# A change to a kernel

A Trainium2 kernel in Tile. Each change is traced through the code before it is run; then its result is given, and at the end why.

## The inputs

From the reference program:

~~~python
D_MODEL = 1024
BATCH = 1
SEQ = 512
DEPTH = 1
D_MIX = 2 * D_MODEL
SSD_INNER = D_MIX // 2
SSD_HEAD_DIM = 64
SSD_HEADS = SSD_INNER // SSD_HEAD_DIM
SSD_GROUPS = 2
SSD_HEADS_PER_GROUP = SSD_HEADS // SSD_GROUPS
SSD_STATE = 128
CONV_WIDTH = 4
CONV_DIM = SSD_INNER + 2 * SSD_GROUPS * SSD_STATE
CHUNK = 128
POOL_WINDOWS = (2, 4, 8, 16)
POOL_WIDTH = D_MIX - SSD_INNER
POOL_GROUP_DIM = POOL_WIDTH // len(POOL_WINDOWS)
IN_PROJ_DIM = SSD_INNER + CONV_DIM + SSD_HEADS + POOL_WIDTH
MEM_LEN = 256
XATTN_HEADS = 4
XATTN_HEAD_DIM = D_MODEL // XATTN_HEADS
D_FF = int(math.ceil((8 * D_MODEL / 3) / 256) * 256)
EPS = 1e-6
kernel_name = "hybrid_ssd_pool_xattn_block"
_drawn_inputs = setup_inputs
def setup_inputs(seed: int = 0) -> dict:
    key = jax.random.key(seed)
    ks = iter(jax.random.split(key, 32))
    f32 = jnp.float32
    def nrm(shape, fan_in):
        return jax.random.normal(next(ks), shape, f32) * (fan_in ** -0.5)
    def gain(shape):
        return 1.0 + 0.02 * jax.random.normal(next(ks), shape, f32)
    L = DEPTH
    x = jax.random.normal(next(ks), (BATCH, SEQ, D_MODEL), f32)
    mem = jax.random.normal(next(ks), (BATCH, MEM_LEN, D_MODEL), f32)
    dt0 = jnp.exp(jax.random.uniform(next(ks), (L, SSD_HEADS), f32, math.log(1e-3), math.log(1e-1)))
    dt_bias = dt0 + jnp.log(-jnp.expm1(-dt0))
    a_log = jnp.log(jax.random.uniform(next(ks), (L, SSD_HEADS), f32, 1.0, 16.0))
    return {
        "x": x,
        "mem": mem,
        "mix_norm": gain((L, D_MODEL)),
        "w_in": nrm((L, D_MODEL, IN_PROJ_DIM), D_MODEL),
        "conv_w": nrm((L, CONV_WIDTH, CONV_DIM), CONV_WIDTH),
        "conv_b": 0.02 * jax.random.normal(next(ks), (L, CONV_DIM), f32),
        "dt_bias": dt_bias,
        "a_log": a_log,
        "d_skip": gain((L, SSD_HEADS)),
        "ssd_norm": gain((L, SSD_INNER)),
        "pool_w": nrm((L, len(POOL_WINDOWS), POOL_GROUP_DIM, POOL_GROUP_DIM), POOL_GROUP_DIM),
        "pool_scale": gain((L, POOL_WIDTH)),
        "w_out_mix": nrm((L, D_MIX, D_MODEL), D_MIX),
        "xattn_norm": gain((L, D_MODEL)),
        "mem_norm": gain((L, D_MODEL)),
        "w_q": nrm((L, D_MODEL, D_MODEL), D_MODEL),
        "w_kv": nrm((L, D_MODEL, 2 * D_MODEL), D_MODEL),
        "w_o": nrm((L, D_MODEL, D_MODEL), D_MODEL),
        "ffn_norm": gain((L, D_MODEL)),
        "w_gate_up": nrm((L, D_MODEL, 2 * D_FF), D_MODEL),
        "w_down": nrm((L, D_FF, D_MODEL), D_FF),
        "final_norm": gain((D_MODEL,)),
    }
def setup_inputs(seed=0):
    import zlib
    import numpy as np
    out = dict(_drawn_inputs(seed))
    spreads = {}
    factors = {'mix_norm': 2.97,
     'conv_b': 3.505,
     'd_skip': 188.158,
     'ssd_norm': 5.442,
     'pool_scale': 5.763,
     'xattn_norm': 8.0,
     'mem_norm': 8.0,
     'ffn_norm': 5.067,
     'final_norm': 20.563}
    for name, (base, spread) in spreads.items():
        noise = np.random.default_rng([zlib.crc32(name.encode()), seed]).standard_normal(out[name].shape)
        drawn = base * np.exp(spread * noise) if base else spread * noise
        out[name] = __import__('jax').numpy.asarray(drawn.astype(out[name].dtype))
    for name, factor in factors.items():
        out[name] = (out[name] * factor).astype(out[name].dtype)
    return out
~~~

## The kernel

This version passes the check below. Parts that the changes do not touch are left out, as marked.

~~~python
from contextlib import ExitStack
import concourse.bass as bass
import concourse.tile as tile
from concourse import mybir
from concourse._compat import with_exitstack
F32 = mybir.dt.float32
F32R = mybir.dt.float32r
AF = mybir.ActivationFunctionType
ALU = mybir.AluOpType
AX = mybir.AxisListType
P = 128
S = 512
DM = 1024
KT = DM // P
NC = 4
# ... lines 16 to 24 left out
CHUNKS = [("g", b, ks, 512) for b in range(5) for ks in ((0, 1), (2, 3))] + [("g", 5, (0, 1, 2, 3), 256)]
# ... lines 26 to 30 left out
SPEC = [
# ... lines 32 to 46 left out
    "U:5.1", "U:5.2 Y:4.0", "U:5.5", "U:5.6 Y:4.1", "U:5.3", "U:5.7", "U:5.4 G",
# ... lines 48 to 50 left out
def hybrid_block(ctx: ExitStack, tc: tile.TileContext, a: dict, out: bass.AP,
# ... lines 52 to 54 left out
    wraw = ctx.enter_context(tc.tile_pool(name="wraw", bufs=wb[0]))
    whi_p = ctx.enter_context(tc.tile_pool(name="whi", bufs=wb[1]))
# ... lines 57 to 65 left out
    def T(base, dt=F32, n=512):
        return act.tile([P, n], dt, tag="a", name=nm("t_" + base))
    def PS(base):
        return psum.tile([P, 512], F32, tag="ps", name=nm(base))
# ... lines 70 to 73 left out
    def col(i, rows=None):
        return vec[:, i:i + 1] if rows is None else vec[rows, i:i + 1]
# ... lines 76 to 80 left out
    nc.vector.memset(ones, 1.0 / DM)
# ... lines 82 to 95 left out
        nc.tensor.matmul(ps, whi, xhi, start=start, stop=False)
        nc.tensor.matmul(ps, whi, xlo, start=False, stop=False)
        nc.tensor.matmul(ps, wlo, xhi, start=False, stop=stop)
    def proj(ps, w, xs, n=P):
# ... lines 100 to 104 left out
    def split_into(hi, lo, src, scale=None):
        if scale is None:
            nc.scalar.copy(hi, src)
            nc.vector.tensor_tensor(out=lo, in0=src, in1=hi.bitcast(F32), op=ALU.subtract)
        else:
            nc.scalar.activation(hi, src, AF.Identity, scale=scale)
            nc.vector.scalar_tensor_tensor(out=lo, in0=src, scalar=scale, in1=hi.bitcast(F32),
                                           op0=ALU.mult, op1=ALU.subtract)
    def split(base, src, scale=None, n=512):
        hi, lo = T(base + "h", F32R, n), T(base + "l", F32R, n)
        split_into(hi, lo, src, scale)
        return hi, lo
    units = {}
    ready = {}
    def add_unit(key, ap, n):
        units[key] = (ap, n)
    def load_strassen(key):
# ... lines 122 to 134 left out
        elif f == 2:
            sw[c, 2] = plain("12", "m2")
        elif f == 4:
            sw[c, 4] = plain("22")
        elif f == 7 or f == 5 and (c, 5) not in sw:
            sw[c, f] = plain("21")
            nc.gpsimd.dma_start(sw[c, f][:, :n], quad("11" if f == 7 else "22"), accum_op=ALU.add)
        ready[key] = None
    def load_unit(key):
# ... lines 144 to 148 left out
        ready[key] = raw
    def split_unit(key):
        n = units[key][1]
        raw = ready[key]
        if key[0] == "s":
            c, f = key[1:]
            if f == 6 and (c, 6) not in sw:
                sw[c, 6] = sw.pop((c, 1))
                nc.vector.tensor_tensor(out=sw[c, 6][:, :n], in0=sw[c, 6][:, :n], in1=sw[c, 5][:, :n], op=ALU.add)
                yield
            if f == 3:
                sw[c, 3] = sw.pop((c, 2))
                add = nc.vector.tensor_tensor(out=sw[c, 3][:, :n], in0=sw[c, 3][:, :n], in1=sw[c, 6][:, :n], op=ALU.add)
                if sw[c, "drained"] is not None:
                    after(add, sw[c, "drained"])
# ... lines 164 to 167 left out
        if key[0] == "s" and f == (6 if CHUNKS[c][0] == "d" else 5):
            sw[c, "drained"] = st["first rest"] if f == 6 else st.get("drained")
        nc.scalar.copy(hi[:, :n], raw[:, :n])
        yield
        nc.vector.tensor_tensor(out=lo[:, :n], in0=raw[:, :n], in1=hi.bitcast(F32)[:, :n], op=ALU.subtract)
        ready[key] = (hi, lo)
        if key[0] == "s" and f == 2 and CHUNKS[c][:2] != ("g", 5):
# ... lines 175 to 177 left out
            nc.gpsimd.dma_start(sw[c, 6][:, :n], sw[c, 5][:, :n], accum_op=ALU.add)
        yield
    def after(later, earlier):
        tc.add_manual_dep(later.ins, earlier.ins.name,
                          mybir.DependencyInfo(mybir.DependencyClass.NoSync, mybir.DependencyReason.DATA),
                          reason="order on one engine")
# ... lines 184 to 189 left out
    def splits(dsts, names, srcs, scale=None):
        out_ = []
        for (b, n), src in zip(names, srcs):
            hi = T(b + "h", F32R, n)
            if scale is None:
                nc.scalar.copy(hi, src)
            else:
                nc.scalar.activation(hi, src, AF.Identity, scale=scale)
            out_.append(hi)
        yield
        for key, (b, n), src, hi in zip(dsts, names, srcs, out_):
            lo = T(b + "l", F32R, n)
            if scale is None:
                nc.vector.tensor_tensor(out=lo, in0=src, in1=hi.bitcast(F32), op=ALU.subtract)
            else:
                nc.vector.scalar_tensor_tensor(out=lo, in0=src, scalar=scale, in1=hi.bitcast(F32),
                                               op0=ALU.mult, op1=ALU.subtract)
# ... lines 207 to 216 left out
    for c, (_, _, pairs, width) in enumerate(CHUNKS):
        for f in (1, 2, 3, 4, 5, 6, 7):
            add_unit(("s", c, f), None, len(pairs) * width)
    sw = {}
    st = {}
# ... lines 222 to 225 left out
    def slot(*items):
        slots.append([i for i in items if i is not None])
    count = {}
    class Rms:
        def __init__(self, base, acc, n=512, o=0, parts=True):
            self.base, self.acc, self.n, self.o, self.parts = base, acc, n, o, parts
        def split(self, full=KT):
            n = self.n
            assert count[self.acc] == full, "the sum of squares is not complete"
            self.src = src = st[self.acc][:, self.o:self.o + n]
            if self.parts:
                hi, lo = T(self.base + "h", F32R, n), T(self.base + "l", F32R, n)
                last = nc.scalar.copy(hi, src)
                self.src = [hi, lo]
            else:
                last = st[self.acc, "sq"]
            self.pre = nc.scalar.preload_act_table_set("natural_log_exp_and_others")
            after(self.pre, last)
            yield
            if self.parts:
                nc.vector.tensor_tensor(out=lo, in0=src, in1=hi.bitcast(F32), op=ALU.subtract)
# ... lines 247 to 254 left out
        def post(self):
            n, base, ps = self.n, self.base, self.ps
            y = T(base + "y", n=n)
            ln = nc.scalar.activation(y, ps[:, :n], AF.Ln, bias=eps)
            after(ln, self.pre)
            nc.scalar.activation(y, y, AF.Exp, scale=-0.5)
            yield
            t = T(base + "t", n=n)
            nc.vector.scalar_tensor_tensor(out=t, in0=ps[:, :n], scalar=eps, in1=y, op0=ALU.add, op1=ALU.mult)
            nc.vector.scalar_tensor_tensor(out=t, in0=t, scalar=-0.5, in1=y, op0=ALU.mult, op1=ALU.mult)
            nc.vector.scalar_tensor_tensor(out=t, in0=t, scalar=1.5, in1=y, op0=ALU.add, op1=ALU.mult)
            st[base,] = t
    def sq_acc(name, src, n=512):
        count[name] = count.get(name, 0) + 1
        if count[name] == 1:
            st[name] = T(name, n=n)
            nc.scalar.activation(st[name], src, AF.Square)
        else:
            sq = T("sq", n=n)
            st[name, "sq"] = nc.scalar.activation(sq, src, AF.Square)
            nc.vector.tensor_tensor(out=st[name], in0=st[name], in1=sq, op=ALU.add)
# ... lines 276 to 281 left out
        it.ps = PS(name)
        return it.ps
    rms1 = Rms("r1", "xacc", parts=False)
    def i_start(its):
        it = Item(keys=["dt"] + [k for i in its[1:] for k in i.keys])
        def prep():
            xt = {}
            for kind, i in [(t[0], int(t[1])) for t in start.split()]:
# ... lines 290 to 292 left out
                elif kind == "w":
                    load_unit(it.keys[i])
                elif kind in "hH":
                    ap, n = units[it.keys[i]]
                    if kind == "h":
                        ready[it.keys[i]] = wraw.tile([P, 1024], F32, tag="raw", name=nm("raw"))
                    c = slice(0, n // 2) if kind == "h" else slice(n // 2, n)
                    nc.sync.dma_start(ready[it.keys[i]][:, c], ap[:, c])
# ... lines 301 to 303 left out
            for kind, i in [(t[0], int(t[1])) for t in start.split()]:
                if kind == "x":
                    st["xg"][i] = split("xg", xt[i], col(V_MIX + i))
                elif kind == "w":
                    drain(split_unit(it.keys[i]))
                elif kind in "hH":
                    n = units[it.keys[i]][1]
                    if kind == "h":
                        raws[i] = ready[it.keys[i]]
                        ready[it.keys[i]] = (whi_p.tile([P, 1024], F32R, tag="hi", name=nm("whi")),
                                             wlo_p.tile([P, 1024], F32R, tag="lo", name=nm("wlo")))
                    c = slice(0, n // 2) if kind == "h" else slice(n // 2, n)
                    hi, lo = ready[it.keys[i]]
                    split_into(hi[:, c], lo[:, c], raws[i][:, c])
                elif kind == "q":
                    sq_acc("xacc", xt[i])
                elif kind == "r":
# ... lines 321 to 323 left out
        def mm():
# ... lines 325 to 329 left out
            for t in smm.split():
# ... lines 331 to 336 left out
                whi, wlo = ready[it.keys[u]]
                mm3(pss[u][0:n, :], whi[:, k * n:(k + 1) * n], wlo[:, k * n:(k + 1) * n],
                    st["xg"][k][0], st["xg"][k][1], k == 0, k == KT - 1)
        it.prep, it.mm = prep, mm
        return it
    def i_norm(*ks):
        def prep():
# ... lines 344 to 353 left out
            if KT - 1 in ks:
                st["decb"], dl = st["decay"]
                nc.scalar.activation(st["decb"], dl, AF.Exp)
        return Item(prep=prep)
    def i_dt():
        it = Item()
        def post():
# ... lines 361 to 363 left out
            R = slice(0, 96)
# ... lines 365 to 369 left out
            nc.vector.tensor_scalar(out=xr[R], in0=xr[R], scalar1=bias, scalar2=0.0, op0=ALU.add, op1=ALU.max)
            e = T("dte")
            nc.scalar.activation(e[R], ax[R], AF.Exp, scale=-1.0)
            na = SM("na", [P, 1])
            nc.scalar.activation(na[R], col(V_ALOG, R), AF.Exp)
            yield
            u = T("dtu")
            nc.vector.tensor_scalar(out=u[R], in0=e[R], scalar1=1.0, scalar2=None, op0=ALU.add)
# ... lines 378 to 380 left out
            nc.vector.scalar_tensor_tensor(out=e[R], in0=u[R], scalar=1.0, in1=e[R],
                                           op0=ALU.subtract, op1=ALU.subtract)
            nc.vector.tensor_tensor(out=l[R], in0=l[R], in1=e[R], op=ALU.subtract)
            dt = T("dt")
            nc.vector.tensor_tensor(out=dt[R], in0=l[R], in1=xr[R], op=ALU.add)
# ... lines 386 to 388 left out
            nc.vector.tensor_tensor_scan(acs[R], smask[R], adt[R], 0.0, ALU.mult, ALU.add)
            d_acs = dram.tile([H, S], F32, name="d_acs")
            d_last = dram.tile([H, NC], F32, name="d_last")
            last = SM("last", [P, NC])
            nc.vector.tensor_copy(last[R], acs[R].rearrange("p (c l) -> p c l", l=P)[:, :, P - 1])
            nc.sync.dma_start(d_acs, acs[32:48, :])
            nc.sync.dma_start(d_last, last[32:48, :])
# ... lines 396 to 404 left out
            for c in range(NC):
                cs = slice(c * P, (c + 1) * P)
                nc.scalar.activation(ex[64:96, cs], acs[64:96, cs], AF.Exp, scale=-1.0,
                                     bias=last[64:96, c:c + 1])
# ... lines 409 to 411 left out
        it.post = post
        return it
    def i_tok():
        it = Item()
# ... lines 416 to 424 left out
        it.mm, it.post = mm, post
        return it
    def i_xbc(i):
        m = XBC_ORDER[i]
        g = i // 6
        it = Item(keys=[("xbc", i)])
        def mm():
            proj(hold(it, "xbc"), ready[("xbc", i)], st["xg" if i < raw_n else "u"])
        def post():
# ... lines 434 to 436 left out
            nc.scalar.activation(y, xr, AF.Identity, scale=col(V_CW + 3 * 12 + m), bias=col(V_CB + m))
            yield
            for s in (1, 2, 3):
                nc.vector.scalar_tensor_tensor(out=y[:, s:], in0=xr[:, :S - s],
                                               scalar=col(V_CW + (3 - s) * 12 + m),
                                               in1=y[:, s:], op0=ALU.mult, op1=ALU.add)
# ... lines 443 to 446 left out
            elif i % 6 == 1:
# ... lines 448 to 451 left out
        it.mm, it.post = mm, post
        return it
    def i_btm(g):
        it = Item()
        def mm():
            pt = hold(it, "btm")
            for c in range(NC):
                cs = slice(c * P, (c + 1) * P)
                nc.tensor.transpose(pt[:, cs], st["Bf", g][:, cs], ident)
        def post():
            yield from splits([("Bt", g)], [("btm", 512)], [it.ps])
        it.mm, it.post = mm, post
        return it
    def i_cb(g):
        it = Item()
        def mm():
# ... lines 468 to 470 left out
            for c in range(NC):
                cs = slice(c * P, (c + 1) * P)
                mm3(ps[:, cs], bh[:, cs], bl[:, cs], ch[:, cs], cl[:, cs], True, True)
# ... lines 474 to 479 left out
        it.mm, it.post = mm, post
        return it
    def i_tokens(g, c):
        it = Item()
        cs = slice(c * P, (c + 1) * P)
        def mm():
            pt = hold(it, "xst")
            for i in range(4):
                nc.tensor.transpose(pt[:, i * P:(i + 1) * P], st["xs", 4 * g + i][:, cs], ident)
# ... lines 489 to 500 left out
        it.mm, it.post = mm, post
        return it
    def i_states(g, c):
        it = Item()
        cs = slice(c * P, (c + 1) * P)
        def mm():
            bh, bl = st["Bt", g]
            xh, xl = st["xd", g, c]
            mm3(hold(it, "st"), bh[:, cs], bl[:, cs], xh, xl, True, True)
        def post():
# ... lines 511 to 513 left out
            else:
# ... lines 515 to 517 left out
                nc.vector.tensor_tensor(out=f, in0=f, in1=it.ps, op=ALU.add)
# ... lines 519 to 521 left out
        it.mm, it.post = mm, post
        return it
    def load_abc(j):
        ts_ = []
        for q in range(2):
            t = T("abc")
            nc.sync.dma_start(t, st["d_acs"][2 * j + q:2 * j + q + 1, :].broadcast_to([P, S]))
            ts_.append(t)
# ... lines 530 to 533 left out
        st["abc", j] = ts_
        st["E", j] = E
    def i_pair(j, load=None):
        g, i = j // 4, j % 4
        it = Item()
        js = slice(i * P, (i + 1) * P)
        def prep():
            tok = st["tok"]
            if load is not None:
# ... lines 543 to 547 left out
            for q in range(2):
# ... lines 549 to 552 left out
                for c in range(NC):
                    cs = slice(c * P, (c + 1) * P)
                    if q in dact:
                        nc.scalar.activation(D[:, cs], abc[:, cs], AF.Relu, scale=-1.0,
                                             bias=tok[:, c, 32 + h:33 + h])
                    else:
                        nc.vector.tensor_scalar(out=D[:, cs], in0=abc[:, cs], scalar1=tok[:, c, 32 + h:33 + h],
                                                scalar2=0.0, op0=ALU.subtract, op1=ALU.min)
            yield
            nc.scalar.activation(E, E, AF.Exp)
            for q in range(2):
                nc.scalar.activation(Ds[q], Ds[q], AF.Exp, scale=-1.0 if q in dact else 1.0)
# ... lines 565 to 572 left out
            for q in range(2):
                nc.vector.tensor_tensor(out=ml[:, :, q, :], in0=Mv[q], in1=mh.bitcast(F32)[:, :, q, :],
                                        op=ALU.subtract)
                yield
            it.mh, it.ml, it.E = mh, ml, E
        def mm():
# ... lines 579 to 581 left out
            for c in range(1, NC):
                ph, pl = st["pr", g, c]
                cs = slice(c * P, (c + 1) * P)
                mm3(it.po[:, (c - 1) * P:c * P], ph[:, js], pl[:, js], ch[:, cs], cl[:, cs], True, True)
            it.pd = psum.tile([P, 1024], F32, tag="pd", name=nm("pd"), bufs=1)
            for c in range(NC):
                xh, xl = st["xc", g, c]
                mm3(it.pd[:, c * 256:(c + 1) * 256], xh[:, js], xl[:, js],
                    mh[:, c].rearrange("p q l -> p (q l)"), ml[:, c].rearrange("p q l -> p (q l)"), True, True)
        def post():
            y = T("y")
            xs = st["xs", j]
            for q in range(2):
                rows = slice(64 * q, 64 * q + 64)
                nc.vector.scalar_tensor_tensor(
                    out=y[rows].rearrange("p (c l) -> p c l", l=P),
                    in0=xs[rows].rearrange("p (c l) -> p c l", l=P),
                    scalar=col(V_DSK + j, rows),
                    in1=it.pd[rows].rearrange("p (c q l) -> p c q l", q=2, l=P)[:, :, q, :],
                    op0=ALU.mult, op1=ALU.add)
                yield
            nc.vector.tensor_tensor(out=it.E, in0=it.po[:, 0:384], in1=it.E, op=ALU.mult)
            nc.vector.tensor_tensor(out=y[:, P:], in0=y[:, P:], in1=it.E, op=ALU.add)
            st["y", j] = y
        it.prep, it.mm, it.post = prep, mm, post
        return it
    def i_z(j):
        it = Item(keys=[("z", j)])
        def mm():
            proj(hold(it, "z"), ready[("z", j)], st["u"])
# ... lines 612 to 615 left out
        it.mm, it.post = mm, post
# ... lines 617 to 629 left out
    def i_v(m):
        it = Item(keys=[("v", m)])
        def mm():
            proj(hold(it, "v"), ready[("v", m)], st["u"])
        def post():
# ... lines 635 to 637 left out
            if w == 2:
                nc.scalar.activation(v, it.ps, AF.Copy, scale=0.5)
                yield
                nc.vector.tensor_tensor(out=d[:, 1:], in0=v[:, :S - 1], in1=v[:, 1:], op=ALU.subtract)
                nc.vector.memset(d[:, 0:1], 0.0)
            else:
# ... lines 644 to 646 left out
                nc.vector.tensor_tensor_scan(sm[:, :w], v[:, :w], zeros[:, :w], 0.0, ALU.add, ALU.add)
                nc.vector.tensor_tensor_scan(sm[:, w:], v[:, w:], v[:, :S - w], sm[:, w - 1:w], ALU.add, ALU.subtract)
                nc.vector.tensor_tensor(out=d[:, :w - 1], in0=sm[:, :w - 1], in1=vec[:, V_RC:V_RC + w - 1],
                                        op=ALU.mult)
                nc.vector.tensor_tensor(out=d[:, :w - 1], in0=d[:, :w - 1], in1=v[:, :w - 1], op=ALU.subtract)
                nc.vector.scalar_tensor_tensor(out=d[:, w - 1:], in0=sm[:, w - 1:], scalar=1.0 / w,
                                               in1=v[:, w - 1:], op0=ALU.mult, op1=ALU.subtract)
            yield
            yield from splits([("pd", m)], [("pd", 512)], [d])
        it.mm, it.post = mm, post
        return it
    def i_pool(g):
        it = Item(keys=[("pw", g // 2)] if g % 2 == 0 else [])
        def mm():
            wh, wl = ready[("pw", g // 2)]
            it.ps = []
            for dt in range(2):
                ps = PS("po")
                it.ps.append(ps)
                for kt in range(2):
                    o = (g % 2) * 512 + kt * 256 + dt * P
                    xh, xl = st["pd", 2 * g + kt]
                    mm3(ps, wh[:, o:o + P], wl[:, o:o + P], xh, xl, kt == 0, kt == 1)
# ... lines 670 to 674 left out
        it.mm, it.post = mm, post
        return it
    def i_op(m):
        it = Item(keys=[("op", m)])
# ... lines 679 to 681 left out
        def mm():
            proj(hold(it, "op"), ready[("op", m)], [st["pg", k] for k in range(8)])
        def post():
            nc.vector.tensor_tensor(out=it.x, in0=it.x, in1=it.ps, op=ALU.add)
            st["hp", m] = it.x
        it.prep, it.mm, it.post = prep, mm, post
# ... lines 688 to 691 left out
    def i_os(m):
        it = Item(keys=[("os", m)])
        def mm():
            proj(hold(it, "os"), ready[("os", m)], [st["yg", k] for k in range(8)])
        def post():
            t = mul("ot", it.ps, st["ry",])
            h = st["hp", m]
            nc.vector.tensor_tensor(out=h, in0=h, in1=t, op=ALU.add)
# ... lines 700 to 704 left out
        it.mm, it.post = mm, post
# ... lines 706 to 718 left out
        it = Item()
# ... lines 720 to 731 left out
        it.mm, it.post = rmsm.mm, post
# ... lines 733 to 735 left out
    def mem_forms(i, even, odd):
        a_, b_ = slice(0, P), slice(P, MEM)
        w = T("vx")
        w5, w7, w6, w4 = [w[:, P * n:P * n + P] for n in range(4)]
        nc.vector.tensor_tensor(out=w5, in0=even[:, a_], in1=even[:, b_], op=ALU.subtract)
        nc.vector.tensor_tensor(out=w7, in0=odd[:, b_], in1=even[:, b_], op=ALU.subtract)
        nc.vector.scalar_tensor_tensor(out=w6, in0=w5, scalar=-1.0, in1=odd[:, b_], op0=ALU.mult, op1=ALU.subtract)
        nc.vector.scalar_tensor_tensor(out=w4, in0=w6, scalar=-1.0, in1=odd[:, a_], op0=ALU.mult, op1=ALU.subtract)
        yield
        hi, lo = split("vx", w)
        for n, f in enumerate((5, 7, 6, 4)):
            st["X", "mn", f, i] = hi[:, P * n:P * n + P], lo[:, P * n:P * n + P]
        for f, k, o in ((1, 0, a_), (2, 1, a_), (3, 1, b_)):
            st["X", "mn", f, i] = tuple(t[:, o] for t in st["mn"][2 * i + k])
    def i_k(h):
        it = Item(keys=[("k", 2 * h), ("k", 2 * h + 1)])
        def mm():
            it.ps = [PS("k") for _ in range(2)]
            for d in range(2):
                wh, wl = ready[("k", 2 * h + d)]
                for k in range(KT):
                    ws = slice(k * P, (k + 1) * P)
                    both = st["mn both"][k]
                    nc.tensor.matmul(it.ps[d], wh[:, ws], both, start=k == 0, stop=False, skip_group_check=True)
                    nc.tensor.matmul(it.ps[d][:, 0:MEM], wl[:, ws], both[:, 0:MEM], start=False, stop=k == KT - 1,
                                     skip_group_check=True)
        def post():
            t, u = T("kr"), T("kf")
            for d in range(2):
                ds_ = slice(d * MEM, (d + 1) * MEM)
                nc.scalar.copy(t[:, ds_], it.ps[d][:, MEM:])
                nc.vector.tensor_tensor(out=u[:, ds_], in0=it.ps[d][:, 0:MEM], in1=t[:, ds_], op=ALU.add)
            yield
            yield from splits([("kT", h)], [("kT", 512)], [u])
        it.mm, it.post = mm, post
        return it
    def i_v2(f):
        it, _, _ = product("v", 0, f, None)
        def post():
# ... lines 775 to 778 left out
            elif f in (2, 3):
                t = st["v", 1 if f == 2 else 6]
                nc.vector.tensor_tensor(out=t, in0=t, in1=ps, op=ALU.add)
                yield from splits([("V", int(f == 3), 0)], [("V", 512)], [t])
            elif f == 7:
                t = st["v", 5]
                nc.vector.scalar_tensor_tensor(out=t, in0=t, scalar=-1.0, in1=ps, op0=ALU.mult, op1=ALU.subtract)
                yield from splits([("V", 1, 1)], [("V", 512)], [t])
            else:
                t = T("vu")
                nc.scalar.activation(t, ps, AF.Copy, scale=-1.0)
                yield from splits([("V", 0, 1)], [("V", 512)], [t])
            yield
        it.post = post
        return it
    def i_q(m):
        it = Item(keys=[("q", m)])
        def mm():
            proj(hold(it, "q"), ready[("q", m)], [st["hg", k] for k in range(8)])
        def post():
            yield from splits([("q", m)], [("q", 512)], [it.ps])
        it.mm, it.post = mm, post
        return it
    def i_r2t():
        it = Item()
# ... lines 804 to 812 left out
        it.mm, it.post = mm, post
        return it
    def i_score(h):
        it = Item()
        def mm():
            kh, kl = st["kT", h]
            it.ps = []
            for b in range(2):
                ps = PS("sc")
                it.ps.append(ps)
                for c in (2 * b, 2 * b + 1):
                    cs = slice(c * P, (c + 1) * P)
                    for d in range(2):
                        qh, ql = st["q", 2 * h + d]
                        ds_ = slice(d * MEM, (d + 1) * MEM)
                        mm3(ps[:, (c % 2) * MEM:(c % 2) * MEM + MEM], qh[:, cs], ql[:, cs],
                            kh[:, ds_], kl[:, ds_], d == 0, d == 1)
        def post():
# ... lines 831 to 833 left out
            for b in range(2):
                pv = it.ps[b].rearrange("p (c m) -> p c m", m=MEM)
                mx = SM("mx", [P, 2])
                nc.vector.tensor_reduce(out=mx, in_=pv, axis=AX.X, op=ALU.max)
                nb = SM("nb", [P, 2])
                nc.vector.scalar_tensor_tensor(out=nb, in0=mx, scalar=-1.0, in1=sc[:, 2 * b:2 * b + 2],
                                               op0=ALU.mult, op1=ALU.mult)
                ssum = SM("ssum", [P, 2])
                p = T("p")
                for ci in range(2):
                    nc.scalar.activation(p[:, ci * MEM:(ci + 1) * MEM], pv[:, ci, :], AF.Exp,
                                         scale=sc[:, 2 * b + ci:2 * b + ci + 1], bias=nb[:, ci:ci + 1],
                                         accum_out=ssum[:, ci:ci + 1])
                yield
                rs = SM("rs", [P, 2])
                nc.vector.reciprocal(rs, ssum)
                for ci in range(2):
                    nc.vector.tensor_scalar(out=p[:, ci * MEM:(ci + 1) * MEM], in0=p[:, ci * MEM:(ci + 1) * MEM],
                                            scalar1=rs[:, ci:ci + 1], scalar2=None, op0=ALU.mult)
                st["p", h].append(p)
        it.mm, it.post = mm, post
        return it
    def i_ptr(h):
        it = Item()
        def mm():
            it.ps = [PS("pT") for _ in range(2)]
            for mt in range(2):
                for c in range(NC):
                    o = (c % 2) * MEM + mt * P
                    nc.tensor.transpose(it.ps[mt][:, c * P:(c + 1) * P], st["p", h][c // 2][:, o:o + P], ident)
        def post():
            yield from splits([("P", h, mt) for mt in range(2)], [("P", 512)] * 2, it.ps)
        it.mm, it.post = mm, post
        return it
    def i_pv(h):
        it = Item()
        def mm():
            it.ps = []
            for d in range(2):
                ps = PS("o")
                it.ps.append(ps)
                o = (h % 2) * 256 + d * P
                for mt in range(2):
                    vh, vl = st["V", mt, h // 2]
                    xh, xl = st["P", h, mt]
                    mm3(ps, vh[:, o:o + P], vl[:, o:o + P], xh, xl, mt == 0, mt == 1)
        def post():
            yield from splits([("o", 2 * h + d) for d in range(2)], [("o", 512)] * 2, it.ps)
        it.mm, it.post = mm, post
        return it
    def i_o(m):
        it = Item(keys=[("o", m)])
        def mm():
            proj(hold(it, "wo"), ready[("o", m)], [st["o", k] for k in range(8)])
        def post():
            h = st["h1", m]
            nc.vector.tensor_tensor(out=h, in0=h, in1=it.ps, op=ALU.add)
            yield
            i, c = m // 2, m % 2
            if c == 0:
                st["F", i] = T("fa"), T("fb")
            for k in range(2):
                nc.scalar.activation(st["F", i][k][:, 256 * c:256 * c + 256], h[:, 256 * k:256 * k + 256],
                                     AF.Identity, scale=col(V_FFN + m))
            yield
            if c == 1:
                yield from forms("fg", i, *st["F", i])
        it.mm, it.post = mm, post
        return it
    BANK = {1: "A", 6: "A", 7: "A", 4: "A", 5: "B", 3: "B", 2: "C"}
    def product(stage, block, f, part):
        x = {"g": "fg", "d": "ff", "v": "mn"}[stage]
        tts = 1 if stage == "v" else 2
        chunks = [c for c, ch in enumerate(CHUNKS) if ch[0] == stage and ch[1] == block]
        pairs = [(c, i, n) for c in chunks for n, i in enumerate(CHUNKS[c][2])]
        width = CHUNKS[chunks[0]][3]
        begins, ends = part in (None, 0), part in (None, 1, 3)
        if part is not None:
            one = chunks[min(part, 1)]
            pairs = [p for p in pairs if p[0] == one]
            if part >= 2:
# ... lines 915 to 920 stand in the diff
                if bank == ("v", "A"):
                    st["vAB"] = psum.tile([P, 1024], F32, tag="pd", name=nm("vAB"), bufs=1)
                    st[bank] = [st["vAB"][:, 0:512]]
                elif bank == ("v", "B"):
                    st[bank] = [st["vAB"][:, 512:1024]]
                else:
                    st[bank] = [PS(stage + BANK[f]) for _ in range(tts)]
# ... lines 928 to 942 stand in the diff
        it, ends, width = product("g", b, f, part)
        def add(base, tt, k):
            g = st[base, tt][:, :width]
            st["drained"] = nc.vector.tensor_tensor(out=g, in0=g, in1=it.ps[tt], op=ALU.add)
            return g
        def gate(g, c):
            st["silu"] = nc.scalar.activation(g, g, AF.Silu, scale=st["r3",][:, c:c + 1])
        def post():
            if f in (1, 6, 5):
                for tt in range(2):
                    t = st["up"[f == 5] + str(f), tt] = T("gu")
                    nc.scalar.copy(t[:, :width], it.ps[tt])
            elif f in (2, 3):
                base, k = ("u1", 0) if f == 2 else ("u6", 1)
                gs = [add(base, tt, k) for tt in range(2)]
                yield
                yield from need("r3")
                for tt in range(2):
                    gate(gs[tt], 2 * k + tt)
                    st["gate", k, tt] = st[base, tt]
            elif f == 7:
                us = [add("p5", tt, 1) for tt in range(2)]
                yield
                for tt in range(2):
                    nc.vector.scalar_tensor_tensor(out=us[tt], in0=us[tt], scalar=st["nr3",][:, 2 + tt:3 + tt],
                                                   in1=st["gate", 1, tt][:, :width], op0=ALU.mult, op1=ALU.mult)
                    st["fft", b, 1, tt] = st["p5", tt]
            else:
                for tt in range(2):
                    g = st["gate", 0, tt][:, :width]
                    st["drained"] = nc.vector.scalar_tensor_tensor(
                        out=g, in0=it.ps[tt], scalar=st["nr3",][:, tt:tt + 1], in1=g, op0=ALU.mult, op1=ALU.mult)
                    st["fft", b, 0, tt] = st["gate", 0, tt]
            yield
        it.post = post if ends else None
        return it
    def i_turnff(b, i):
        it = Item()
        def mm():
            it.ps = psum.tile([P, 1024], F32, tag="pd", name=nm("ffT"), bufs=1)
            for k in (1, 0):
                for c in range(2):
                    for tt in range(2):
                        o = 512 * k + 256 * c + P * tt
                        nc.tensor.transpose(it.ps[:, o:o + P], st["fft", b, k, tt][:, (2 * i + c) * P:(2 * i + c + 1) * P],
                                            ident)
        def post():
            F = T("fa"), T("fb")
            for k in (1, 0):
                nc.scalar.copy(F[k], it.ps[:, 512 * k:512 * k + 512])
            yield
            yield from forms("ff", 2 * b + i, *F)
        it.mm, it.post = mm, post
        return it
    def forms(x, i, FA, FB):
        lo_, hi_ = slice(0, 256), slice(256, 512)
        def cast(base, src, w=None):
            h = T(base, F32R)
            nc.scalar.copy(h if w is None else h[:, w], src)
            return h
        def rest(dst, src, h):
            nc.vector.tensor_tensor(out=dst, in0=src, in1=h.bitcast(F32), op=ALU.subtract)
        H1 = cast("xh", FA)
        H4 = cast("xq", FB[:, hi_], lo_)
        M = T("x57")
        nc.vector.tensor_tensor(out=M[:, lo_], in0=FA[:, lo_], in1=FB[:, lo_], op=ALU.subtract)
        nc.vector.tensor_tensor(out=M[:, hi_], in0=FB[:, hi_], in1=FB[:, lo_], op=ALU.subtract)
        yield
        L1 = T("xl", F32R)
        st["first rest"] = nc.vector.tensor_tensor(out=L1, in0=FA, in1=H1.bitcast(F32), op=ALU.subtract)
        st["X", x, 1, i], st["X", x, 2, i] = (H1[:, lo_], L1[:, lo_]), (H1[:, hi_], L1[:, hi_])
        H2 = cast("xh", M)
        N = T("x64")
        nc.vector.scalar_tensor_tensor(out=N[:, lo_], in0=M[:, lo_], scalar=-1.0, in1=FB[:, hi_],
                                       op0=ALU.mult, op1=ALU.subtract)
        nc.vector.scalar_tensor_tensor(out=N[:, hi_], in0=N[:, lo_], scalar=-1.0, in1=FA[:, hi_],
                                       op0=ALU.mult, op1=ALU.subtract)
        yield
        H3 = cast("xh", N)
        L2 = T("xl", F32R)
        rest(L2, M, H2)
        st["X", x, 5, i], st["X", x, 7, i] = (H2[:, lo_], L2[:, lo_]), (H2[:, hi_], L2[:, hi_])
        yield
        rest(H4[:, hi_], FB[:, hi_], H4[:, lo_])
        st["X", x, 3, i] = H4[:, lo_], H4[:, hi_]
        L3 = T("xl", F32R)
        rest(L3, N, H3)
        st["X", x, 6, i], st["X", x, 4, i] = (H3[:, lo_], L3[:, lo_]), (H3[:, hi_], L3[:, hi_])
    def i_turn(r, c):
        it = Item()
        def mm():
            pt = hold(it, "hT")
            for i in range(4):
                nc.tensor.transpose(pt[:, i * P:(i + 1) * P], st["h1", 4 * r + i][:, c * P:(c + 1) * P], ident)
        def post():
            st["h", c, r] = T("hT")
            nc.scalar.copy(st["h", c, r], it.ps)
            if (r, c) == (0, 0):
                st["s3"] = small.tile([P, 32], F32, tag="s3", name="s3", bufs=1)
            nc.scalar.activation(T("sq"), st["h", c, r], AF.Square, accum_out=st["s3"][:, 4 * r + c:4 * r + c + 1])
            if (r, c) == (1, 3):
                yield
                v, y, w, p, n = [st["s3"][:, o:o + 4] for o in (8, 12, 16, 20, 24)]
                nc.vector.tensor_tensor(out=v, in0=st["s3"][:, 0:4], in1=st["s3"][:, 4:8], op=ALU.add)
                nc.vector.tensor_scalar(out=v, in0=v, scalar1=1.0 / DM, scalar2=EPS, op0=ALU.mult, op1=ALU.add)
                nc.scalar.activation(y, v, AF.Ln)
                nc.scalar.activation(y, y, AF.Exp, scale=-0.5)
                nc.vector.tensor_tensor(out=w, in0=v, in1=y, op=ALU.mult)
                nc.vector.tensor_tensor(out=w, in0=w, in1=y, op=ALU.mult)
                nc.vector.tensor_scalar(out=w, in0=w, scalar1=-0.5, scalar2=1.5, op0=ALU.mult, op1=ALU.add)
                nc.vector.tensor_tensor(out=p, in0=w, in1=y, op=ALU.mult)
                st["drained"] = nc.vector.tensor_scalar(out=n, in0=p, scalar1=-1.0, scalar2=None, op0=ALU.mult)
                st["nr3",], st["r3",] = n, p
        it.mm, it.post = mm, post
        return it
    INTO = {1: (0, 0, 1), 2: (0, 0, 1), 6: (0, 1, 1), 5: (1, 1, -1), 7: (1, 1, -1), 3: (0, 1, 1), 4: (1, 0, -1)}
    def i_down(p, f, part=None):
        it, ends, _ = product("d", p, f, part)
        def post():
            r, k, sign = INTO[f]
            last = p == 2
            if last and f == 2:
# ... lines 1065 to 1090 stand in the diff
        nc.vector.tensor_tensor(out=h, in0=h, in1=st["G"][0], op=ALU.mult)
    def i_gain():
        def prep():
            st["G"] = []
# ... lines 1095 to 1126 stand in the diff
    dt = i_dt()
    slot(i_start([dt, x0, x1]), Item(post=dt.post), Item(post=x0.post), Item(post=x1.post))
    def num(t):
        return [int(c) for c in t.split(".")]
    makers = {
        "x": i_xbc, "z": i_z, "v": i_v, "p": i_pool, "op": i_op, "os": i_os, "bt": i_btm, "cb": i_cb,
        "tk": i_tok, "n": i_norm, "ab": lambda j: Item(prep=lambda: load_abc(j)), "t": i_tokens, "s": i_states,
        "P": lambda j: i_pair(j, j + 1 if j < 7 else None), "g": i_gate,
        "ys": lambda: Item(prep=rmsy.split), "yr": lambda: rm(rmsy), "ml": i_memld, "mm": i_mem, "k": i_k,
        "r2": lambda: rm(rms2), "rt": i_r2t, "q": i_q, "S": i_score, "T": i_ptr, "V": i_v2, "vf": i_memforms, "O": i_pv,
        "o": i_o, "U": i_gu, "Y": i_turnff, "H": i_turn, "d": i_down, "G": i_gain,
    }
    for line in (spec or SPEC):
        its = []
        for tok_ in line.split():
            name, _, arg = tok_.partition(":")
            its.append(makers[name](*(num(arg) if arg else [])))
        slot(*its)
    plan = []
    need_ = []
    for sl in slots:
        for it in sl:
            plan.extend(it.keys)
        need_.append(len(plan))
    lead = len(slots[0][0].keys)
    plan = plan[lead:]
    lpos = spos = 0
    def advance(t):
        nonlocal lpos, spos
        want = need_[min(t, len(slots) - 1)] - lead
        while spos < want:
            while lpos < min(spos + (7 if plan[spos][0] == "s" else wb[0] - 1), len(plan)):
                load_unit(plan[lpos])
                lpos += 1
            yield from split_unit(plan[spos])
            spos += 1
    def begin(sl, phase):
        gens = []
        for it in sl:
            fn = getattr(it, phase)
            if fn is not None:
                gens.append((fn.__qualname__.split(".")[-3] + "." + phase, fn))
        return gens
    def run(fns):
        live = []
        for name, fn in fns:
            live.append((name, fn, None))
        first = True
        rounds = 0
        while live:
            rounds += 1
            assert rounds < 500, "an item waits for a value that no other item makes"
            nxt = []
            for name, fn, g in live:
                done = False
                if first:
                    g = fn()
                    if g is None:
                        done = True
                if not done:
                    try:
                        next(g)
                    except StopIteration:
                        done = True
                if dbg is not None:
                    dbg(nc, name, (), st)
                if not done:
                    nxt.append((name, fn, g))
            first = False
            live = nxt
    engs = {"p": mybir.EngineType.PE, "a": mybir.EngineType.Activation, "d": mybir.EngineType.DVE, "s": mybir.EngineType.SP}
    with tc.manual_schedule(engines={engs[e] for e in eng}) if eng else ExitStack():
        head = ExitStack()
        head.enter_context(tc.manual_schedule(engines={engs[e] for e in "ads" if e not in eng}))
        run(begin(slots[0], "prep"))
        for t in range(len(slots) + 1):
            if t == hu:
                head.close()
            work = []
            if t > 0:
# ... lines 1207 to 1213 left out
            if t < len(slots):
                for name, fn in begin(slots[t], "mm"):
                    fn()
                    if dbg is not None:
# ... lines 1218 to 1220 left out
def _pack(inp):
# ... lines 1222 to 1249 left out
    for c, (stage, b, pairs, n) in enumerate(CHUNKS):
        for q, (r, k) in enumerate(((0, 0), (0, 1), (1, 0), (1, 1))):
            for j, i in enumerate(pairs):
                src = {"d": lambda: wd[i, k, :, r], "v": lambda: wv2[i, k, :, r],
                       "g": lambda: wg[i, k, :, r, 512 * b:512 * b + n]}[stage]
# ... lines 1255 to 1280 left out
def kernel(**inputs):
# ... lines 1282 to 1288 left out
    out = nc.dram_tensor("out", (S, DM), F32, kind="ExternalOutput").ap()
# ... lines 1290 to 1293 left out
~~~

## The check

Each version is built for the chip and then run in the instruction-level simulator with its race detector on. The run must end, and the outputs must be finite and agree with the reference within bounds. A version can fail by a data race, a semaphore race, a deadlock, NaN or inf, wrong values, a read of memory that it has not written, or a refusal by the build. The simulator fills memory that was never written with NaN and refuses most reads of bytes that still belong to an earlier tile. Tile gives a tile its slot at its first write; tiles of one tag take their slots in the order in which the code first writes them, while other ready work may be reordered; a deadlock over slots is found when the kernel is built.

## Change 1, to the kernel above

~~~diff
--- before.py
+++ after.py
@@ -915,6 +915,7 @@
                 pairs = pairs[part - 2:part - 1]
             chunks = [one] if part < 3 else []
         it = Item(keys=[("s", c, f) for c in chunks])
+        cut = stage == "d" and block == 2 and f == 4
         def mm():
             bank = (stage, BANK[f])
             if f in (1, 2, 5) and begins:
@@ -928,15 +929,16 @@
             it.ps = [t[:, :width] for t in st[bank]]
             for tt in range(tts):
                 ts_ = slice(tt * P, (tt + 1) * P)
-                first = f in (1, 2, 5) and begins
-                for c, i, n in pairs:
-                    wh, wl = ready[("s", c, f)]
-                    ws = slice(width * n, width * n + width)
-                    xh, xl = st["X", x, f, i]
-                    for p, w in ((xh, wh), (xl, wh), (xh, wl)):
-                        nc.tensor.matmul(it.ps[tt], p[:, ts_], w[:, ws], start=first,
-                                         stop=(c, i, n) == pairs[-1] and p is xh and w is wl, skip_group_check=True)
-                        first = False
+                for o, e in ((0, width // 2), (width // 2, width)) if cut and tt else ((0, width),):
+                    first = f in (1, 2, 5) and begins
+                    for c, i, n in pairs:
+                        wh, wl = ready[("s", c, f)]
+                        ws = slice(width * n + o, width * n + e)
+                        xh, xl = st["X", x, f, i]
+                        for p, w in ((xh, wh), (xl, wh), (xh, wl)):
+                            nc.tensor.matmul(it.ps[tt][:, o:e], p[:, ts_], w[:, ws], start=first,
+                                             stop=(c, i, n) == pairs[-1] and p is xh and w is wl, skip_group_check=True)
+                            first = False
         it.mm = mm
         return it, ends, width
     def i_gu(b, f, part=None):
@@ -1065,26 +1067,50 @@
                 st["pre"] = nc.scalar.preload_act_table_set("natural_log_exp_and_others")
                 after(st["pre"], st["silu"])
             for tt in range(2):
-                h = st["h", 2 * k + tt, r]
-                st["drained"] = nc.vector.tensor_tensor(out=h, in0=h, in1=it.ps[tt],
-                                                        op=ALU.add if sign > 0 else ALU.subtract)
-                if last and f in (2, 3, 7, 4):
-                    squares(2 * k + tt, r)
-                if last and f == 2:
-                    gain(tt)
-                if last and f == 4:
-                    final([tt])
+                c = 2 * k + tt
+                h = st["h", c, r]
+                for half in (slice(0, 256), slice(256, 512)) if last and f == 4 and tt else (slice(0, 512),):
+                    d = nc.vector.tensor_tensor(out=h[:, half], in0=h[:, half], in1=it.ps[tt][:, half],
+                                                op=ALU.add if sign > 0 else ALU.subtract)
+                    st["drained"] = d
+                    if last and f in (7, 4):
+                        queue("DVE", d)
+                    if last and f in (2, 3, 7, 4):
+                        squares(c, r, half)
+                if last and f in (2, 3):
+                    gain(c)
+                    if last and f == 4 and tt and half.start == 0:
+                        scale(3, 1)
+                        chain(0)
+                if last and f == 7:
+                    chain(c)
+                    scale(c, 0)
             if last and f == 7:
-                gain(2)
-                gain(3)
-                final([2, 3])
+                scale(2, 1)
+            if last and f == 4:
+                st["half"]()
+                chain(1)
+                scale(0, 0)
+                scale(1)
             yield
         it.post = post if ends else None
         return it
-    def squares(c, r):
-        if (c, r) == (0, 0):
+    tail = {}
+    def queue(engine, ins):
+        if engine in tail:
+            after(ins, tail[engine])
+        tail[engine] = ins
+    def squares(c, r, half):
+        if "s4" not in st:
             st["s4"] = small.tile([P, 32], F32, tag="s4", name="s4", bufs=1)
-        nc.scalar.activation(T("sq"), st["h", c, r], AF.Square, accum_out=st["s4"][:, 4 * r + c:4 * r + c + 1])
+        o = 20 if (c, r, half.start) == (1, 1, 0) else 4 * r + c
+        sq = nc.scalar.activation(T("sq")[:, half], st["h", c, r][:, half], AF.Square, accum_out=st["s4"][:, o:o + 1])
+        if r:
+            queue("ACT", sq)
+        if o == 20:
+            q = st["s4"][:, 1:2]
+            st["half"] = lambda: queue("DVE", nc.vector.scalar_tensor_tensor(
+                out=q, in0=st["s4"][:, o:o + 1], scalar=1.0 / DM, in1=q, op0=ALU.mult, op1=ALU.add))
     def gain(c):
         h, q = st["h", c, 0], st["s4"][:, c:c + 1]
         nc.vector.tensor_scalar(out=q, in0=q, scalar1=1.0 / DM, scalar2=EPS, op0=ALU.mult, op1=ALU.add)
@@ -1095,32 +1121,42 @@
             for r in range(2):
                 t = T("gain")
                 nc.sync.dma_start(t, a["fin"][:, 512 * r:512 * r + 512].broadcast_to([P, 512]))
+                nc.scalar.activation(t, t, AF.Copy, scale=-0.5)
                 st["G"].append(t)
         return Item(prep=prep)
-    def final(cs):
-        v, y, w, p = [st["s4"][:, o + cs[0]:o + cs[-1] + 1] for o in (4, 8, 12, 16)]
-        nc.vector.scalar_tensor_tensor(out=v, in0=v, scalar=1.0 / DM, in1=st["s4"][:, cs[0]:cs[-1] + 1],
-                                       op0=ALU.mult, op1=ALU.add)
+    def chain(c):
+        q, v, y, w, p = [st["s4"][:, o + c:o + c + 1] for o in (0, 4, 8, 12, 16)]
+        if c == 1:
+            queue("DVE", nc.vector.scalar_tensor_tensor(out=v, in0=v, scalar=1.0 / DM, in1=q, op0=ALU.mult, op1=ALU.add))
+        else:
+            nc.gpsimd.tensor_scalar(out=v, in0=v, scalar1=1.0 / DM, scalar2=q, op0=ALU.mult, op1=ALU.add)
         ln = nc.scalar.activation(y, v, AF.Ln)
         after(ln, st["pre"])
-        nc.scalar.activation(y, y, AF.Exp, scale=-0.5)
-        if len(cs) == 1:
-            nc.vector.scalar_tensor_tensor(out=w, in0=v, scalar=y, in1=y, op0=ALU.mult, op1=ALU.mult)
+        queue("ACT", ln)
+        queue("ACT", nc.scalar.activation(y, y, AF.Exp, scale=-0.5))
+        if c == 1:
+            scale(0, 1)
+            queue("DVE", nc.vector.scalar_tensor_tensor(out=w, in0=v, scalar=y, in1=y, op0=ALU.mult, op1=ALU.mult))
+            queue("DVE", nc.vector.scalar_tensor_tensor(out=p, in0=w, scalar=3.0, in1=y, op0=ALU.subtract, op1=ALU.mult))
         else:
-            nc.vector.tensor_tensor(out=w, in0=v, in1=y, op=ALU.mult)
-            nc.vector.tensor_tensor(out=w, in0=w, in1=y, op=ALU.mult)
-        nc.vector.tensor_scalar(out=w, in0=w, scalar1=-0.5, scalar2=1.5, op0=ALU.mult, op1=ALU.add)
-        nc.vector.tensor_tensor(out=p, in0=w, in1=y, op=ALU.mult)
-        for c in cs:
-            rows = slice(c * P, (c + 1) * P)
-            r_ = st["s4"][:, 16 + c:17 + c]
-            for r in range(2):
-                o = st["h", c, r]
-                if r == 0:
-                    nc.scalar.activation(o, o, AF.Copy, scale=r_)
-                else:
-                    nc.vector.scalar_tensor_tensor(out=o, in0=o, scalar=r_, in1=st["G"][1], op0=ALU.mult, op1=ALU.mult)
-                nc.sync.dma_start(out[rows, 512 * r:512 * r + 512], o)
+            nc.gpsimd.tensor_tensor(out=w, in0=v, in1=y, op=ALU.mult)
+            nc.gpsimd.tensor_tensor(out=w, in0=w, in1=y, op=ALU.mult)
+            nc.gpsimd.tensor_scalar(out=p, in0=w, scalar1=3.0, scalar2=y, op0=ALU.subtract, op1=ALU.mult)
+    def scale(c, *rs):
+        rows = slice(c * P, (c + 1) * P)
+        r_ = st["s4"][:, 16 + c:17 + c]
+        for r in rs or (0, 1):
+            o = st["h", c, r]
+            if r == 1:
+                queue("DVE", nc.vector.scalar_tensor_tensor(out=o, in0=o, scalar=r_, in1=st["G"][1],
+                                                            op0=ALU.mult, op1=ALU.mult))
+                nc.sync.dma_start(out[rows, 512:], o)
+            elif c < 2:
+                queue("ACT", nc.scalar.activation(o, o, AF.Copy, scale=r_))
+                (nc.scalar if c == 1 else nc.sync).dma_start(out[rows, 0:512], o)
+            else:
+                nc.gpsimd.tensor_scalar(out=o, in0=o, scalar1=r_, scalar2=None, op0=ALU.mult)
+                nc.sync.dma_start(out[rows, 0:512], o)
     def rm(r):
         return Item(mm=r.mm, post=r.post)
     x0, x1 = i_xbc(0), i_xbc(1)
~~~

### Trace

1. The hunks in order.
 - `product`: adds `cut`, true only for stage d, block 2, f 4. For tt = 1 the matmuls then run in two column halves, 0:256 and 256:512, of the same PSUM tile.
 - `i_down.post`: the add into `st["h", c, r]` is split the same way for f 4, tt 1. `gain` moves to f 2 and 3. Calls to `chain`, `scale` and `st["half"]` replace `final`.
 - `tail`/`queue`: one chain of manual order edges per engine name.
 - `squares`: takes a half, and uses s4 column 20 for (1, 1, half 0).
 - `i_gain`: scales each gain tile by -0.5 on ScalarE.
 - `final` is removed. `chain(c)` computes s4 columns 4+c, 8+c, 12+c and 16+c. `scale(c, *rs)` reads column 16+c, multiplies `h` and stores it to `out`.

2. The split matmuls. For f = 4, `first = f in (1, 2, 5) and begins` is False, so neither half clears the bank's bits. Each half gets all pairs and three terms, into `it.ps[tt][:, o:e]` with the weight slice `width * n + o` to `width * n + e`. The weight and output columns agree: with `width` = 512 (the post reads 512 columns), tt = 1 covers 0:256 and then 256:512. Could VectorE read half 0 while TensorE writes half 1 of the same bank? The Trainium skill's PSUM page calls such overlap a collision, even at disjoint columns. However, both accesses are to one tracked PSUM tile, and Tile serialises two engines on the same bank. This closes.

3. Which square sums exist. From `INTO`, the last contributions are f 2 to (r 0, c 0 and 1), f 3 to (r 0, c 2 and 3), f 7 to (r 1, c 2 and 3) and f 4 to (r 1, c 0 and 1). `squares` writes s4 column 4*r + c:
 - f 2 writes columns 0 and 1.
 - f 3 writes columns 2 and 3.
 - f 7 writes columns 6 and 7.
 - f 4, tt 0 writes column 4.
 - f 4, tt 1 writes column 20, then column 5.
 Column 20 lies outside the v, y, w, p columns 4 to 19, and s4 has 32 columns, so nothing overlaps.

4. `st["half"]`. It is set when `o == 20`, which occurs at f 4, tt 1, half 0, and it is called after the tt loop of f 4. It adds column 20 / DM to column 1, which `gain(1)` has already turned into a mean plus EPS. `chain(1)` then adds column 5 / DM. All three sums enter, so the value is complete.

5. `gain`. The call is `gain(c)` under `if last and f in (2, 3):`. f 2 has k = 0 and gives c 0 and 1; f 3 has k = 1 and gives c 2 and 3. Each follows its `squares(c, 0, ...)`. The gain tiles now hold -0.5·g, and `p` is (w − 3)·y, so the product is g·(1.5 − 0.5·w)·y, which is the old Newton step. This is consistent for both column halves, since r 0 uses `G[0]` and r 1 uses `G[1]`.

6. Engine legality. `nc.gpsimd.tensor_scalar` and `nc.gpsimd.tensor_tensor` touch s4 and `h`, both SBUF tiles. The PSUM operand `it.ps` is read only by `nc.vector`, so the rule that GpSimd has no PSUM access holds. The two output DMA issuers are `nc.sync` and `nc.scalar`.

7. `queue`. Each call adds an edge from the previous instruction of the same name to the new one, in code order. The "DVE" calls pass vector instructions, and the "ACT" calls pass scalar ones. The edges run forward along the code, so by themselves they form no cycle.

8. The calls to `chain` and `scale`, by hand. The printed nesting is:
 `if last and f in (2, 3):`
 `    gain(c)`
 `    if last and f == 4 and tt and half.start == 0:`
 `        scale(3, 1)`
 `        chain(0)`
 Is the inner `if` ever true? It is one level deeper than `if last and f in (2, 3):`, at the same depth as `gain(c)`. Inside it f is 2 or 3, so `f == 4` is False on every trip. It is also outside the `half` loop; even without the outer condition, f 4, tt 1 would arrive there with `half.start` 256. The two calls never run.

9. What the remaining calls cover.
 - f 7, tt 0: `chain(2)`, `scale(2, 0)`.
 - f 7, tt 1: `chain(3)`, `scale(3, 0)`.
 - After the f 7 loop: `scale(2, 1)`.
 - After the f 4 loop: `st["half"]()`, `chain(1)`, which itself calls `scale(0, 1)`, then `scale(0, 0)` and `scale(1)`, that is r 0 and 1.
 No other call of `chain(0)` or `scale(3, 1)` appears in the new code, and `final` is gone.

10. Who writes s4 column 16? `p` is `st["s4"][:, 16 + c:17 + c]`, written only by `chain(c)`. The executed calls are chain 1, 2 and 3, which write columns 17, 18 and 19. `squares` writes 0 to 7 and 20; `gain` and `st["half"]` touch columns 0 to 3. So column 16 has no writer.

11. Who reads it? `scale(0, 1)`, called inside `chain(1)`, has `r_ = st["s4"][:, 16:17]` and passes it as `scalar=r_` to the VectorE multiply of `st["h", 0, 1]`. `scale(0, 0)` passes it as `scale=r_` to ScalarE. Could the slot hold earlier data? The s4 tile has its own tag `"s4"` with `bufs=1` and is made once, under `if "s4" not in st:`. Column 16 is therefore unwritten at the read on every schedule. Its bytes are the simulator's NaN fill, and, if the read were let through, the product would carry NaN into `out` rows 0 to 127.

12. The second omission. With `scale(3, 1)` skipped, `out[384:512, 512:]` receives no DMA, and `st["h", 3, 1]` is never normalised. That output quarter of the last row block stays unwritten. It would be seen only when outputs are compared, after the read in step 11.

13. Ranking. The split matmuls, the extra column 20, the sign folding and the order edges hold. The nested condition is dead code, so `chain(0)` and `scale(3, 1)` vanish. The first fault met is the read of s4 column 16, never written, at `scale(0, 1)`; it is certain on any schedule. The missing store comes later. The forecast is a refused or flagged read of unwritten memory, with NaN as the nearest alternative label.

Verdict before the run: it reads memory that it has not written, or goes out of bounds (chance of passing: 2 in 100).

### Result

The version read memory that it had not written, or went out of bounds.

~~~text
RuntimeError: Attempt to read data for sbuf tensor s4_7205 (id: 1302) accessed memory that's uninitialized
~~~

## Trying a fix

Steps 8 to 11 already found this fault: `s4_7205` is the `s4` tile, and column 16 lacks `chain(0)`. The repair has to run both skipped calls once, at f 4, tt 1, half 0, so the inner `if` belongs inside the `half` loop after `squares`.

~~~diff
--- before.py
+++ after.py
@@ -1078,9 +1078,9 @@
                     if last and f in (2, 3, 7, 4):
                         squares(c, r, half)
-                if last and f in (2, 3):
-                    gain(c)
                     if last and f == 4 and tt and half.start == 0:
                         scale(3, 1)
                         chain(0)
+                if last and f in (2, 3):
+                    gain(c)
                 if last and f == 7:
                     chain(c)
~~~

At the first half of tt 1, column 4 from tt 0 and column 0 from `gain(0)` are written, so `chain(0)` fills column 16 before `scale(0, 1)` reads it. `scale(3, 1)` follows `chain(3)` and restores the missing store. The new order edges still run forward in code order, so they add no cycle. The left-out item order, slot pressure, or a race hidden by the early stop remain as smaller risks. Chance of passing: 88 in 100.

The patched version passed the check.

The run confirms that both calls run where their operands are ready and that the left-out item order and slot use allow it in the simulator; the patched version was not run on a chip. The patch cures the fault: column 16 gets its writer and the skipped store returns. It adds only the order edges that the change gives those calls, and gives up no part of the change. The split matmuls were not tested alone.

## Why change 1 failed

What decides the case is that a column read as a scale, as `s4` column 16 is here, needs an earlier write; the rule comes from the check and the message. Before the change `final` protected these lines: it wrote the `p` column of each c in `cs` and then scaled with it, so no scale could run without its chain. A chip would be harmed (not run): by the code, rows 0 to 127 are scaled by an undefined value, and `out[384:512, 512:]` gets no store.

The trace in hindsight. The forecast was right. Step 8 decided it by testing the nested condition against f, and steps 9 to 11 counted the `chain` calls. Step 12 has one false size: "That output quarter of the last row block". `out[384:512, 512:]` is 512 of 1024 columns, so half of that block. Its second fault, the skipped `scale(3, 1)`, is real and absent from the patched version, where the same moved test runs it. Step 2's `width` = 512 was inferred, since the d entries of `CHUNKS` are left out. That f 2 and f 7 of block 2 come before f 4, as step 4 and the try take it, rests on left-out lines of `SPEC`; the pass bears it out. The pass of the patched version bears out, for the simulator and only together, what steps 2, 6 and 7 say of the split matmuls, the GpSimd operands and the `queue` edges.

To carry over. When a change moves per-column calls under nested conditions, evaluate each inner test for every value the outer test admits, and list which calls run, so that each column read later has a writer.
